# A change to a kernel

A Trainium2 kernel in Tile for eight cores. Each change is traced through the code before it is run; then its result is given, and at the end why.

## The inputs

From the reference program:

~~~python
D_MODEL = 1024
BATCH = 1
SEQ = 2048
DEPTH = 1
CHUNK = 64
PLE_DIM = 256
CONV_WIDTH = D_MODEL // 2
CONV_GROUPS = 8
CONV_K = 3
RWKV_WIDTH = D_MODEL - CONV_WIDTH
RWKV_HEAD = 64
RWKV_HEADS = RWKV_WIDTH // RWKV_HEAD
DECAY_LORA = 64
AICL_LORA = 64
GATE_LORA = 128
D_FF = 2816
FFN_CONV_K = 3
NORM_EPS = 1e-6
GN_EPS = 64e-5
RWKV_COLS = 3 * RWKV_WIDTH + DECAY_LORA + AICL_LORA + GATE_LORA
IN_COLS = 3 * CONV_WIDTH + RWKV_COLS
kernel_name = "hymba_shortconv_rwkv7_convffn_ple"
_drawn_inputs = setup_float32
def setup_float32(seed: int = 0) -> dict:
    key = jax.random.key(0)
    ks = jax.random.split(key, 32)
    n = lambda k, shape, scale: jax.random.normal(k, shape, jnp.float32) * scale
    gain = lambda k, shape: 1.0 + 0.02 * jax.random.normal(k, shape, jnp.float32)
    L = DEPTH
    return {
        "x": n(ks[0], (BATCH, SEQ, D_MODEL), 1.0),
        "p": n(ks[1], (DEPTH, BATCH, SEQ, PLE_DIM), 1.0),
        "mix_norm_g": gain(ks[2], (L, D_MODEL)),
        "w_in": n(ks[3], (L, D_MODEL, IN_COLS), D_MODEL ** -0.5),
        "conv_mix_w": n(ks[4], (L, CONV_K, CONV_WIDTH), CONV_K ** -0.5),
        "rwkv_mu": jax.random.uniform(ks[5], (L, RWKV_COLS), jnp.float32),
        "rwkv_w0": jax.random.uniform(ks[6], (L, RWKV_WIDTH), jnp.float32, -4.0, 1.0),
        "rwkv_w_up": n(ks[7], (L, DECAY_LORA, RWKV_WIDTH), 0.1 * DECAY_LORA ** -0.5),
        "rwkv_a0": n(ks[8], (L, RWKV_WIDTH), 0.5),
        "rwkv_a_up": n(ks[9], (L, AICL_LORA, RWKV_WIDTH), 0.5 * AICL_LORA ** -0.5),
        "rwkv_g_up": n(ks[10], (L, GATE_LORA, RWKV_WIDTH), GATE_LORA ** -0.5),
        "rwkv_k_k": 0.85 + n(ks[11], (L, RWKV_WIDTH), 0.05),
        "rwkv_k_a": 1.0 + n(ks[12], (L, RWKV_WIDTH), 0.05),
        "rwkv_r_k": n(ks[13], (L, RWKV_HEADS, RWKV_HEAD), 0.1),
        "rwkv_gn_w": gain(ks[14], (L, RWKV_WIDTH)),
        "rwkv_gn_b": n(ks[15], (L, RWKV_WIDTH), 0.02),
        "w_out": n(ks[16], (L, D_MODEL, D_MODEL), D_MODEL ** -0.5),
        "ffn_norm_g": gain(ks[17], (L, D_MODEL)),
        "ffn_w_up": n(ks[18], (L, D_MODEL, 2 * D_FF), D_MODEL ** -0.5),
        "ffn_conv_w": n(ks[19], (L, FFN_CONV_K, 2 * D_FF), FFN_CONV_K ** -0.5),
        "ffn_conv_b": n(ks[20], (L, 2 * D_FF), 0.02),
        "ffn_w_down": n(ks[21], (L, D_FF, D_MODEL), D_FF ** -0.5),
        "ple_w_proj": n(ks[22], (L, PLE_DIM, D_MODEL), PLE_DIM ** -0.5),
        "ple_norm_g": gain(ks[23], (L, D_MODEL)),
        "ple_gate_norm_g": gain(ks[24], (L, D_MODEL)),
        "ple_w_gate": n(ks[25], (L, D_MODEL, D_MODEL), D_MODEL ** -0.5),
        "final_norm_g": gain(ks[26], (D_MODEL,)),
    }
def setup_float32(seed=0):
    import zlib
    import numpy as np
    out = dict(_drawn_inputs(seed))
    spreads = {}
    factors = {'rwkv_w_up': 8.0,
     'rwkv_k_k': 7.025,
     'rwkv_k_a': 3.366,
     'rwkv_gn_w': 8.0,
     'rwkv_gn_b': 8.0,
     'ffn_norm_g': 4.933,
     'ffn_conv_b': 4.942,
     'ple_norm_g': 64.0,
     'ple_gate_norm_g': 64.0,
     'final_norm_g': 7.856}
    for name, (base, spread) in spreads.items():
        noise = np.random.default_rng([zlib.crc32(name.encode()), seed]).standard_normal(out[name].shape)
        drawn = base * np.exp(spread * noise) if base else spread * noise
        out[name] = __import__('jax').numpy.asarray(drawn.astype(out[name].dtype))
    for name, factor in factors.items():
        out[name] = (out[name] * factor).astype(out[name].dtype)
    return out
def setup_inputs():
    return {k: jnp.asarray(v).astype(jnp.bfloat16) for k, v in setup_float32(0).items()}
~~~

## The kernel

This version passes the check below. Parts that the changes do not touch are left out, as marked.

~~~python
import numpy as np
import concourse.bass as bass
import concourse.tile as tile
from concourse import mybir
from concourse.libnrt import ArmIdentity
from concourse.kernels.custom_comms.operand import get_peer_info
F32 = mybir.dt.float32
F16 = mybir.dt.float16
BF = mybir.dt.bfloat16
AF = mybir.ActivationFunctionType
OP = mybir.AluOpType
KAP = 0.5 * float(np.exp(-0.5))
EPS = 1e-6
# ... lines 14 to 17 left out
def _consts():
    i = np.arange(128)
    ident = (i[:, None] == i[None, :]).astype(np.float32)
# ... lines 21 to 31 left out
    ii = (q[:, None] == t[None, :]).astype(np.float32)
# ... lines 33 to 38 left out
def _to_rank0():
# ... lines 40 to 42 left out
    for a in arms:
        me = a.logical % 8
# ... lines 45 to 48 left out
def kernel(tc, ins, outs):
    nc = tc.nc
    V, S, G, PE, SY = nc.vector, nc.scalar, nc.gpsimd, nc.tensor, nc.sync
# ... lines 52 to 54 left out
    pid = SY.partition_id()
    pid_v = V.partition_id()
    grp = [list(range(8))]
    cpool = tc.alloc_tile_pool(name="const", bufs=1)
    wpool = tc.alloc_tile_pool(name="wts", bufs=13)
    ppool = tc.alloc_tile_pool(name="pers", bufs=1)
    psum = tc.alloc_tile_pool(name="ps", bufs=4, space=bass.MemoryType.PSUM)
    psum2 = tc.alloc_tile_pool(name="ps2", bufs=2, space=bass.MemoryType.PSUM)
    psum3 = tc.alloc_tile_pool(name="ps3", bufs=2, space=bass.MemoryType.PSUM)
    def ps(dt=F32):
        if dt == F32:
            return psum.tile([128, 512], F32, name="ps", tag="ps")
        return psum.tile([128, 1024], dt, name="ps16", tag="ps")
    def pc2(dt=F32):
        return psum2.tile([128, 512 if dt == F32 else 1024], dt, name="pc", tag="pc")
    def pcv(dt=F32):
        return psum3.tile([128, 512 if dt == F32 else 1024], dt, name="pv", tag="pv")
    x_in, x_d = ins["x"], None
    rpool = tc.alloc_tile_pool(name="rwkv", bufs=1)
    nh = cpool.tile([128, 4], F32, name="nh")
# ... lines 75 to 85 left out
    for _ in range(30):
        PE.matmul(pz[:, 0:256], lhsT=zw[:, 0:128], rhs=zw[:], start=True, stop=True)
    g_mix = rpool.tile([128, 1024], BF, name="g_mix", tag="Kb")
    S.dma_start(out=g_mix[:], in_=ins["mix_norm_g"][0, :].partition_broadcast(128))
    xt = ppool.tile([128, 2, 1024], BF, name="xt", tag="xt")
    xh = rpool.tile([2, 1024], BF, name="xh", tag="bon")
    V.memset(xh[:], 0.0)
    row0 = SY.snap(pid * 256)
    for tt in range(2):
# ... lines 95 to 98 left out
    S.dma_start(out=cst[:, 0:128], in_=cdram[:, 0:128])
    ident = cst[:, 0:128]
# ... lines 101 to 104 left out
    ii = cst[:, 896:960]
# ... lines 106 to 115 left out
        (eng or S).dma_start(out=t[:], in_=ap.partition_broadcast(128))
# ... lines 117 to 123 left out
        G.dma_start(out=prow[r:r + n, :], in_=ins[nm][0, :].rearrange("(n p) -> n p", p=128))
# ... lines 125 to 135 left out
    pt = ppool.tile([128, 2, 256], BF, name="pt")
# ... lines 137 to 141 left out
    def late_loads():
        G.dma_start(out=gup[:], in_=ins["rwkv_g_up"][0])
        G.dma_start(out=pt[:], in_=ins["p"][0, 0].rearrange("(t q) d -> q t d", q=128))
        G.dma_start(out=frow[0:88, 0, :], in_=ins["ffn_conv_w"][0, 0:2, :].rearrange("j c -> (j c)").rearrange("(n p) -> n p", p=128))
        G.dma_start(out=crow[:], in_=ins["conv_mix_w"][0].rearrange("j c -> (j c)").rearrange("(n p) -> n p", p=128))
        G.dma_start(out=frow[0:44, 1, :], in_=ins["ffn_conv_w"][0, 2, :].rearrange("(n p) -> n p", p=128))
        G.dma_start(out=frow[44:88, 1, :], in_=ins["ffn_conv_b"][0, :].rearrange("(n p) -> n p", p=128))
        return gbc("g_ple", ins["ple_norm_g"][0, :], eng=G), gbc("g_ffn", ins["ffn_norm_g"][0, :], eng=G)
    def wload(src, kk, pool=None, after=None):
        t = (pool or wpool).tile([128, 2048], BF, name="w", tag="w")
        if after is not None:
            G.tensor_copy(t[0:2, 0:1], after[:, 0:1])
        v = t[:].rearrange("p (k c) -> p k c", k=kk)
        SY.dma_start(out=v, in_=src)
# ... lines 156 to 170 left out
    wo = [wload(w_o[:, 2 * i:2 * i + 2, :], 2) for i in range(4)]
    w_u = ins["ffn_w_up"][0].rearrange("(ko p) c -> p ko c", p=128)
    junk = ppool.tile([128, 1024], BF, name="junk")
    def rstd_of(ss, n, tag):
        ms = ppool.tile([128, n], F32, name="ms_" + tag)
        V.tensor_scalar(ms[:], ss, 1.0 / 1024.0, EPS, OP.mult, OP.add)
        rs = ppool.tile([128, n], F32, name="rs_" + tag)
        G.tensor_tensor(rs[:], ms[:], nh[:, 0:n], OP.pow)
        return rs
    hT = rpool.tile([128, 8, 258], F16, name="hT")
    ss0 = ppool.tile([128, 3], F32, name="ss0")
# ... lines 182 to 210 stand in the diff
    prt = ps(BF)
    identb = cpool.tile([128, 128], BF, name="identb")
    V.tensor_copy(identb[:], ident)
    PE.transpose(prt[:, 0:42], prow[:], identb[0:42, 0:42])
    par = cpool.tile([128, 64], F32, name="par")
    V.tensor_copy(par[:, 0:42], prt[:, 0:42])
    omu = cpool.tile([128, 14], F32, name="omu")
    V.tensor_scalar(omu[:], par[:, 0:14], -1.0, 1.0, OP.mult, OP.add)
    def pc(nm, i):
        return par[:, off[nm] + i:off[nm] + i + 1]
    hw0 = cpool.tile([128, 8], F32, name="hw0")
    V.tensor_scalar_mul(hw0[:], par[:, off["rwkv_w0"]:off["rwkv_w0"] + 8], 0.5)
    V.tensor_scalar_mul(hw0[:, 4:8], hw0[:, 4:8], -1.0)
    hka = cpool.tile([128, 8], F32, name="hka")
    V.tensor_scalar_mul(hka[:, 0:4], par[:, off["rwkv_k_a"]:off["rwkv_k_a"] + 4], -0.5)
    V.tensor_scalar(hka[:, 4:8], hka[:, 0:4], 1.0, None, OP.add)
# ... lines 227 to 231 left out
    def late_consts():
        fp = ps(BF)
        PE.transpose(fp[:, 0:12], crow[:], identb[0:12, 0:12])
        V.tensor_copy(cw[:], fp[:, 0:12])
        for i in range(2):
            fp = ps(BF)
            PE.transpose(fp[:, 0:88], frow[:, i, :], identb[0:88, 0:88])
            V.tensor_copy(fpar[:, 88 * i:88 * i + 88], fp[:, 0:88])
        V.tensor_scalar_mul(fv[:, :, 22:44], fv[:, :, 22:44], ASC)
        for j in range(4):
            V.tensor_scalar_mul(blkr[:, j, :], blk, pc("rk", j))
# ... lines 243 to 245 left out
    def proj(w, n, pool=ps):
        p_ = pool()
        for ko in range(8):
            PE.matmul(p_[:, 0:258], lhsT=w[n // 2][:, ko, (n % 2) * 128:(n % 2) * 128 + 128], rhs=hT[:, ko, :], start=ko == 0, stop=ko == 7)
        return p_
    zs = rpool.tile([128, 14, 256], F16, name="zs")
    tmpz = tc.alloc_tile_pool(name="tmpz", bufs=3)
    dpool = tc.alloc_tile_pool(name="dtmp", bufs=2)
    def lerp(p_, m):
        t0 = tmpz.tile([128, 256], F16, name="t0")
        S.activation(t0[:], p_[:, 2:258], AF.Copy, scale=omu[:, m:m + 1])
        V.scalar_tensor_tensor(zs[:, m, :], p_[:, 1:257], par[:, m:m + 1], t0[:], OP.mult, OP.add)
# ... lines 258 to 275 left out
    AR = rpool.tile([128, 2, 4, 256], BF, name="AR", tag="AR")
# ... lines 277 to 282 left out
    yT = rpool.tile([128, 8, 256], F16, name="yT")
# ... lines 284 to 289 left out
        p_ = pc2()
# ... lines 291 to 299 left out
    def key(j):
        V.tensor_scalar_mul(kkr[:, j, :], zs[:, 4 + j, :], pc("rwkv_k_k", j))
        V.tensor_tensor(sq[:, j, :], kkr[:, j, :], kkr[:, j, :], OP.mult)
    def decay_in():
        for w in range(2):
            p_ = pc2()
            PE.matmul(p_[:], lhsT=tw[:, 128 * w:128 * w + 128], rhs=wup[:], start=True, stop=True)
            S.activation(thw[:, w, :], p_[:], AF.Tanh, scale=0.5)
    def a_in(jj):
        p_ = pcv()
        for q in range(2):
            j = 2 * jj + q
            PE.matmul(p_[:, 256 * q:256 * q + 256], lhsT=aup[:, 128 * j:128 * j + 128], rhs=zs[:, 12, :], start=True, stop=True)
        return p_
    def gatea(jj, pa):
        for q in range(2):
            j = 2 * jj + q
            S.activation(tha[:, j, :], pa[:, 256 * q:256 * q + 256], AF.Tanh, scale=-0.5, bias=hw0[:, 4 + j:5 + j])
    def decays(j):
        p_ = cumsum(j)
        S.activation(ep[:, j, :, :], p_, AF.Exp, scale=-KAP)
        S.activation(em[:, j, :, :], p_[:, :, 1:65], AF.Exp, scale=KAP)
    def prep_a(j):
        f_ = dpool.tile([128, 256], F16, name="f_")
        S.activation(f_[:], tha[:, j, :], AF.Identity, scale=hka[:, j:j + 1], bias=hka[:, 4 + j:5 + j])
        G.tensor_tensor(k2[:, j, :], f_[:], zs[:, 4 + j, :], OP.mult)
        G.tensor_tensor(v3(Kh[:, j, :]), v3(k2[:, j, :]), em[:, j, :, :], OP.mult)
        G.tensor_copy(dcol[:, j, :], ep[:, j, :, 64])
    def prep_r(j):
        V.tensor_tensor(v3(AR[:, 0, j, :]), v3(kkr[:, j, :]), ep[:, j, :, 0:64], OP.mult)
        V.tensor_tensor(v3(AR[:, 1, j, :]), v3(zs[:, j, :]), ep[:, j, :, 1:65], OP.mult)
    def prep_b(j):
        a_ = dpool.tile([128, 256], F16, name="a_", tag="a_")
        V.scalar_tensor_tensor(a_[:], tha[:, j, :], 1.0, kkr[:, j, :], OP.subtract, OP.mult)
        V.tensor_tensor(nb[:, j, :], r2[j // 2][:, 256 * (j % 2):256 * (j % 2) + 256], a_[:], OP.mult)
        V.tensor_tensor(v3(Bh[:, j, :]), v3(nb[:, j, :]), em[:, j, :, :], OP.mult)
    lerp(proj(wl, 0), 12)
    S.activation(tw[0:64, :], zs[0:64, 12, :], AF.Tanh)
    lerp(proj(wl, 1), 13)
    p_ = proj(wk, 0)
# ... lines 340 to 344 left out
    key(1)
    decays(0)
    decays(1)
    gatea(0, pa[0])
    lerp(proj(wk, 2), 6)
    key(2)
    lerp(proj(wk, 3), 7)
# ... lines 352 to 357 stand in the diff
        for tt in range(2):
            PE.matmul(psq[:, 8 * tt + 2 * j:8 * tt + 2 * j + 2], lhsT=sq[:, j, 128 * tt:128 * tt + 128], rhs=pair, start=True, stop=True)
    V.reciprocal(rc[:], psq[:, 0:16])
    V.tensor_scalar_min(rhi[:], rc[:], 5e23)
    prep_r(0)
    lerp(proj(wr, 1), 1)
    r2 = [None] * 2
    def inv_norm(jj):
        r2[jj] = pcv()
        for q in range(2):
            for tt in range(2):
                expand(r2[jj][:, 256 * q + 128 * tt:256 * q + 128 * tt + 128], tt, 4 * jj + 2 * q)
# ... lines 370 to 375 left out
    prep_b(1)
    lerp(proj(wr, 2), 2)
    lerp(proj(wr, 3), 3)
    inv_norm(1)
    prep_a(2)
    prep_a(3)
    for j in (2, 3):
# ... lines 383 to 397 stand in the diff
            got = []
            for nm, w in (("cg", wc), ("cx", wx), ("cb", wb)):
                p_ = pcv()
                for ko in range(8):
                    PE.matmul(p_[:, 0:258], lhsT=w[n // 2][:, ko, (n % 2) * 128:(n % 2) * 128 + 128], rhs=hT[:, ko, :], start=ko == 0, stop=ko == 7)
                    if ko == 7:
                        t = dpool.tile([128, 258], F16, name=nm, bufs=3)
                        S.copy(t[:], p_[:, 0:258])
                        got.append(t)
                    yield 1
            def finish(n=n, got=got):
                cg, cx, cb = got
                E = V if n == 3 else G
                E.tensor_tensor(cx[:], cx[:], cg[:], OP.mult)
                cv = dpool.tile([128, 256], F16, name="cv")
                E.tensor_scalar_mul(cv[:], cx[:, 2:258], cw[:, 8 + n:8 + n + 1])
                for sh in (1, 0):
                    cs_ = dpool.tile([128, 256], F16, name="cs")
                    E.tensor_scalar_mul(cs_[:], cx[:, sh:sh + 256], cw[:, 4 * sh + n:4 * sh + n + 1])
                    E.tensor_tensor(cv[:], cv[:], cs_[:], OP.add)
                E.tensor_tensor(yT[:, n, :], cb[:, 2:258], cv[:], OP.mult)
            later.append(finish)
    filler = conv_steps()
    def fill(n):
        for _ in range(n):
            if next(filler, 0) == 0:
                break
    def flush():
        while later:
            later.pop(0)()
    cnt = [0]
    def ev(dst, src):
        cnt[0] += 1
        (S.copy if cnt[0] % 2 else V.tensor_copy)(dst, src)
    HALF = (((0, 0), (1, 1)), ((1, 0), (0, 1)))
    def pairs():
        for hp in HALF:
            for hd in range(8):
                for w, c in hp:
                    yield w, hd, c, slice(64 * c, 64 * c + 64)
    X0 = rpool.tile([128, 16, 128], F16, name="X0", tag="Xa")
    Vp = rpool.tile([128, 16, 128], F16, name="Vp")
    G.memset(Vp[:, :, 0:64], 0.0)
# ... lines 441 to 447 left out
    TT = [rpool.tile([128, 16, 64], F16, name="TT%d" % i, tag="TT%d" % i) for i in range(2)]
# ... lines 449 to 451 left out
    def gram(jp, w):
        pe = [ps(), ps()]
        for c in range(2):
            sl = slice(64 * c, 64 * c + 64)
            tk = slice(128 * w + 64 * c, 128 * w + 64 * c + 64)
            for q in range(2):
                j = 2 * jp + q
                for e in range(2):
                    fs = slice(64 * e, 64 * e + 64)
                    PE.matmul(pe[e][sl, 256 * q:256 * q + 128], lhsT=Bh[fs, j, tk], rhs=AR[fs, :, j, tk], start=True, stop=True)
                for e in range(2):
                    fs = slice(64 * e, 64 * e + 64)
                    PE.matmul(pe[e][sl, 256 * q + 128:256 * q + 256], lhsT=Kh[fs, j, tk], rhs=AR[fs, :, j, tk], start=True, stop=True)
                for e in range(2):
                    fs = slice(64 * e, 64 * e + 64)
                    PE.matmul(pl[e][sl, 64 * (4 * w + j):64 * (4 * w + j) + 64], lhsT=AR[fs, 0, j, tk], rhs=Bh[fs, j, tk], start=True, stop=True)
        return pe
    masks = []
    def gram_out(jp, w, pe):
        for e in range(2):
            u0 = 8 * w + 4 * jp + e
            pv_ = pe[e][:].rearrange("p (u a t) -> p u a t", u=2, a=4)
            n = 4 * jp + 2 * w + e
            V.tensor_tensor(GM[:, u0:u0 + 3:2, 0::2, :], pv_[:, :, 0::2, :], m4(mask[:, 0:64]), OP.mult)
            S.copy(stg[:, n, :, :, :], pv_[:, :, 1::2, :])
            masks.append((u0, stg[:, n, :, :, :]))
    def tokmaj(srct, dst, dt, idn, ev):
        p_ = ps(dt)
        for w in range(2):
# ... lines 481 to 503 stand in the diff
        G.tensor_tensor(v3(Bb[:, j, :]), v3(nb[:, j, :]), ec_[:], OP.mult)
        G.tensor_tensor(v3(Kb[:, j, :]), v3(k2[:, j, :]), ec_[:], OP.mult)
    dgt = [rpool.tile([128, 2, 8, 64], F16, name="dg0", tag="kkr"), rpool.tile([128, 2, 8, 64], F16, name="dg1", tag="ec")]
    dg = [dgt[c4 // 2][:, c4 % 2, :, :] for c4 in range(4)]
    for c4 in range(4):
        G.tensor_tensor(dg[c4].rearrange("p (j e) k -> p j (e k)", e=2),
                        ident.rearrange("p (o t) -> p o t", o=1).broadcast_to([128, 4, 128]),
                        dcol[:, :, c4:c4 + 1].broadcast_to([128, 4, 128]), OP.mult)
    for n, (u0, sv) in enumerate(masks):
# ... lines 513 to 519 stand in the diff
            for j in range(4):
                PE.matmul(p_[:, 128 * j:128 * j + 128], lhsT=zs[:, 8 + j, 128 * w:128 * w + 128], rhs=cen, start=True, stop=True)
            S.copy(Vt[:, 8 * w:8 * w + 8, :], p_[:].rearrange("p (u k) -> p u k", k=64))
    def akv():
        pu = [ps(), ps()]
        for w, hd, c, sl in pairs():
            u = 8 * w + hd
            PE.matmul(pu[w][sl, 64 * hd:64 * hd + 64], lhsT=GM[sl, u, 2, :], rhs=Vt[sl, u, :], start=True, stop=True)
        for w in range(2):
            S.copy(X0[:, 8 * w:8 * w + 8, 64:128], pu[w][:].rearrange("p (u k) -> p u k", k=64))
# ... lines 530 to 537 stand in the diff
        Tc, Tn = TT[(lv - 1) % 2], TT[lv % 2]
        def pt_of(sl, u):
            return GM[sl, u, 0, :] if lv == 1 else PTc[sl, u, :]
        pp = [ps(), ps()]
        for w, hd, c, sl in pairs():
            u = 8 * w + hd
            PE.matmul(pp[w][sl, 64 * hd:64 * hd + 64], lhsT=pt_of(sl, u), rhs=Pc[sl, u, :], start=True, stop=True)
        for w in range(2):
            (V.tensor_copy if w else S.copy)(fl(Pn, w), pp[w][:])
        if lv < 5:
            pq = [ps(), ps()]
            for w, hd, c, sl in pairs():
                u = 8 * w + hd
                PE.matmul(pq[w][sl, 64 * hd:64 * hd + 64], lhsT=Pc[sl, u, :], rhs=pt_of(sl, u), start=True, stop=True)
# ... lines 552 to 562 stand in the diff
        for w, hd, c, sl in pairs():
            u = 8 * w + hd
            PE.matmul(pT_[w][sl, 64 * hd:64 * hd + 64], lhsT=Pn[sl, u, :], rhs=Tc[sl, u, :], start=False, stop=lv == 5,
                      skip_group_check=True)
        for w in range(2):
            (V.tensor_copy if w else S.copy)(fl(Tn, w), pT_[w][:])
    Tf = TT[1]
    RH = rpool.tile([128, 3, 8, 64], F16, name="RH", tag="PTb")
    pr = {}
    def rh_add(c4, lt, rt, last):
        sl = slice(64 * (c4 % 2), 64 * (c4 % 2) + 64)
        for hd in range(8):
            u = 8 * (c4 // 2) + hd
            PE.matmul(pr[c4][:, 64 * hd:64 * hd + 64], lhsT=lt[sl, u, :], rhs=rt[sl, u, :], start=False,
                      stop=last and hd == 7, skip_group_check=True)
    def rh_start(c4, pool):
# ... lines 579 to 584 stand in the diff
    for g in range(2):
        px_ = [ps(), ps()]
        for hp in HALF:
            for i in range(4):
                for w, c in hp:
                    u = 8 * w + 4 * g + i
                    sl = slice(64 * c, 64 * c + 64)
                    PE.matmul(px_[w][sl, 128 * i:128 * i + 128], lhsT=Tf[sl, u, :], rhs=X0[sl, u, :], start=True, stop=True)
# ... lines 593 to 595 left out
    for g in range(2):
        ov = pt1[g][0:64, :].rearrange("p (h f) -> p h f", h=4)
        PE.matmul(ov[:, :, 0:64], lhsT=isum[:, 0:64], rhs=dg[0][:, 4 * g:4 * g + 4, :], start=True, stop=False, skip_group_check=True)
        for i in range(4):
            hd = 4 * g + i
            PE.matmul(ov[:, i, 64:128], lhsT=Kt[0:64, hd, :], rhs=Vt[0:64, hd, :], start=False, stop=False, skip_group_check=True)
    for g in range(2):
        ov = pt1[g][0:64, :].rearrange("p (h f) -> p h f", h=4)
        for i in range(4):
            hd = 4 * g + i
            PE.matmul(ov[:, i, :], lhsT=Bt[0:64, hd, :], rhs=X[0:64, hd, :], start=False, stop=i == 3, skip_group_check=True)
        ev(T[1][0:64, 4 * g:4 * g + 4, :].rearrange("p a b -> p (a b)"), pt1[g][0:64, :])
    for c4 in (1, 2, 3):
        if c4 == 3:
            rh_start(3, ps)
        rh_add(c4, X, Bt, True)
        ev(RH[:, c4 - 1, :, :].rearrange("p a b -> p (a b)"), pr[c4][:])
    for c4 in (2, 3):
        for g in range(2):
            p_ = ps()
            for i in range(4):
# ... lines 617 to 622 stand in the diff
        for i in range(4):
            hd = 4 * g + i
            for q in range(2):
                PE.matmul(p_[0:64, 128 * i + 64 * q:128 * i + 64 * q + 64], lhsT=T[3][:, hd, 64 * q:64 * q + 64],
                          rhs=RH[:, 2, hd, :], start=True, stop=True)
        ev(snd[:, 4 * g:4 * g + 4, :, :].rearrange("p a b c -> p (a b c)"), p_[0:64, :])
    order1.__exit__(None, None, None)
    rcv_ = rpool.tile([64, 9, 1024], F16, name="rcv", tag="rcv")
    rcv = rcv_[:, 1:9, :]
    with tc.collective(replica_groups=grp, shared_outs=[rcv], sems=1) as cc:
        inc = cc.remote_dma_broadcast_einops(rcv, snd[:].rearrange("p a b c -> p (a b c)"), remote_sem=cc.sems[0],
                                             repeat="R p f -> S p R f")
        cc.wait_inc(cc.sems[0], inc, acquire=[rcv])
# ... lines 636 to 638 left out
    pT = ppool.tile([128, 2, 2, 128], BF, name="pT")
    p_ = pcv(BF)
    for tt in range(2):
        for k in range(2):
            PE.transpose(p_[:, (2 * tt + k) * 128:(2 * tt + k + 1) * 128], pt[:, tt, 128 * k:128 * k + 128], identb[:])
    S.copy(pT[:].rearrange("p a b c -> p (a b c)"), p_[:, 0:512])
    FO = rpool.tile([128, 8, 256], F16, name="FO", tag="Xa")
    F0 = rpool.tile([128, 3, 8, 64], F16, name="F0", tag="Pb")
    for w in range(2):
        pf = [ps(), ps()]
        for e in range(2):
            for c in range(2):
                PE.matmul(pf[c][:].rearrange("p (h t) -> p h t", t=64)[:, e::2, :], lhsT=sel[e],
                          rhs=AR[:, 1, :, 128 * w + 64 * c:128 * w + 64 * c + 64], start=e == 0, stop=False, skip_group_check=True)
        for lt, gi in ((Vp, 3), (X, 1)):
            for hd in range(8):
                u = 8 * w + hd
                for c in range(2):
                    sl = slice(64 * c, 64 * c + 64)
                    PE.matmul(pf[c][:, 64 * hd:64 * hd + 64], lhsT=lt[sl, u, :], rhs=GM[sl, u, gi, :], start=False,
                              stop=lt is X and hd == 7, skip_group_check=True)
# ... lines 660 to 664 left out
    for c4 in (1, 2, 3):
        p_ = ps()
        for hd in range(8):
            PE.matmul(p_[:, 64 * hd:64 * hd + 64], lhsT=T[c4][:, hd, :], rhs=F0[:, c4 - 1, hd, :], start=True, stop=True)
        ev(FO[:, :, 64 * c4:64 * c4 + 64], p_[:].rearrange("p (h t) -> p h t", h=8))
    g1 = rpool.tile([128, 4, 256], F16, name="g1", tag="Bb")
    g2 = rpool.tile([128, 4, 256], F16, name="g2", tag="Kb")
    def gate_bonus(j):
        p_ = ps()
        PE.matmul(p_[:, 0:256], lhsT=gup[:, 128 * j:128 * j + 128], rhs=sg[:], start=True, stop=True)
        PE.matmul(p_[:, 256:512], lhsT=blkr[:, j, :], rhs=bon[:, j, :], start=True, stop=True)
        return p_
# ... lines 677 to 695 stand in the diff
            for i in range(4):
                hd = 4 * g2_ + i
                o_ = p_[0:64, 64 * i:64 * i + 64]
                PE.matmul(o_, lhsT=rv[:, r_, hd, 1, :], rhs=ident[0:64, 0:64], start=True, stop=r_ == 0)
                if r_ > 0:
# ... lines 701 to 716 stand in the diff
        pO.append(p_)
        for q in range(2):
            for e in range(2):
# ... lines 720 to 725 stand in the diff
        S.activation(osq[:], pO[jj][:], AF.Square)
        for q in range(2):
            for tt in range(2):
                PE.matmul(pvc[:, 8 * tt + 4 * jj + 2 * q:8 * tt + 4 * jj + 2 * q + 2], lhsT=osq[:, 256 * q + 128 * tt:256 * q + 128 * tt + 128],
# ... lines 730 to 740 stand in the diff
        on = dpool.tile([128, 512], F16, name="on")
# ... lines 742 to 768 stand in the diff
            for hh in range(2):
# ... lines 770 to 777 stand in the diff
    e_ = ppool.tile([128, 2, 1024], F16, name="e_", tag="xt")
    ssp = ppool.tile([128, 4], F32, name="ssp")
    ssq = ppool.tile([128, 2], F32, name="ssq")
    def ple_mm(tt):
        got = []
        for hh in range(2):
            p_ = pcv()
            for k in range(2):
                PE.matmul(p_[:], lhsT=pT[:, tt, k, :], rhs=wppv[:, k, 512 * hh:512 * hh + 512], start=k == 0, stop=k == 1)
            got.append(p_)
        return got
    def ple_out(tt, got):
        for hh in range(2):
# ... lines 791 to 805 stand in the diff
    hm = ppool.tile([2, 1024], F16, name="hm")
    V.tensor_copy(hm[:], hal[:, bass.ds(pid_v, 1), :].rearrange("p o f -> p (o f)"))
    dpool.release()
    tmpz.release()
    rpool.release()
    fpool = tc.alloc_tile_pool(name="ffn", bufs=1, reuse_waits="tile")
    w2pool = tc.alloc_tile_pool(name="wts2", bufs=11, reuse_waits="tile")
    tpool = tc.alloc_tile_pool(name="ftmp", bufs=3, reuse_waits="tile")
    g_gate = gbc("g_gate", ins["ple_gate_norm_g"][0, :], fpool, G)
    g_fin = gbc("g_fin", ins["final_norm_g"][:], fpool, G)
    hr2 = fpool.tile([128, 2, 1024], BF, name="hr2")
    def ple_end():
        sspv = ssp[:].rearrange("p (a b) -> p a b", b=2)
        V.tensor_tensor(ssq[:], sspv[:, :, 0], sspv[:, :, 1], OP.add)
        rse = rstd_of(ssq[:], 2, "ple")
        for tt in range(2):
            V.tensor_scalar(e_[:, tt, :], e_[:, tt, :], rse[:, tt:tt + 1], 0.5, OP.mult, OP.mult)
    act = fpool.tile([128, 22, 256], F16, name="act")
    cyc = [0]
    def pany():
        cyc[0] += 1
        return ((ps, pc2, ps, pcv) if ch < 10 else (ps, pcv, ps))[cyc[0] % (4 if ch < 10 else 3)]()
    def up_mm(w, base, p_, c0, c1):
        for ko in range(8):
            PE.matmul(p_[:, c0:c1], lhsT=w[:, ko, base:base + 128], rhs=hT2[:, ko, c0:c1], start=ko == 0, stop=ko == 7)
    def up_post(p_, n):
        cvt = tpool.tile([128, 256], F32, name="cvt")
        S.activation(cvt[:], p_[:, 2:258], AF.Identity, scale=fv[:, 2, n:n + 1], bias=fv[:, 3, n:n + 1])
        V.scalar_tensor_tensor(cvt[:], p_[:, 1:257], fv[:, 1, n:n + 1], cvt[:], OP.mult, OP.add)
        V.scalar_tensor_tensor(cvt[:], p_[:, 0:256], fv[:, 0, n:n + 1], cvt[:], OP.mult, OP.add)
        return cvt
    def glu(n, gt, vl):
        sl_ = tpool.tile([128, 256], F16, name="sl_")
        S.activation(sl_[:], gt[:], AF.Silu)
        G.tensor_tensor(act[:, n, :], sl_[:], vl[:], OP.mult)
    for ch in range(11):
        w1 = wload(w_u[:, :, 256 * ch:256 * ch + 256], 8)
        w2 = wload(w_u[:, :, 2816 + 256 * ch:2816 + 256 * ch + 256], 8)
        if ch == 0:
            early = []
            for q in range(2):
                for w in (w1, w2):
                    p_ = (pc2 if q == 0 else ps)()
                    up_mm(w, 128 * q, p_, 2, 258)
                    early.append(p_)
            p_ = ps(F16)
            for k in range(8):
                PE.transpose(p_[:, 2 * k:2 * k + 2], hm[:, 128 * k:128 * k + 128], ident[0:2, 0:2])
            V.tensor_copy(hT2[:, :, 0:2], p_[:, 0:16].rearrange("p (a b) -> p a b", a=8))
# ... lines 855 to 858 left out
        for q in range(2):
            n = 2 * ch + q
            tiles = []
            for i, w in enumerate((w1, w2)):
                p_ = early[2 * q + i] if ch == 0 else pany()
                up_mm(w, 128 * q, p_, 0, 2 if ch == 0 else 258)
                tiles.append(up_post(p_, 22 * i + n))
# ... lines 866 to 871 left out
    ob = fpool.tile([128, 2, 1024], BF, name="ob")
# ... lines 873 to 879 left out
    def down(tt, hh, k0, k1):
        for k in range(k0, k1):
            PE.matmul(pd[tt][hh][:], lhsT=act[:, k, 128 * tt:128 * tt + 128], rhs=wd[k // 2][:, k % 2, halves(hh)],
                      start=k == 0, stop=k == 21)
    def resid(tt, hh):
        xs = x1[:, tt, halves(hh)]
        V.scalar_tensor_tensor(xs, pd[tt][hh][:], 1.0 / ASC, xs, OP.mult, OP.add)
        V.tensor_tensor(hr2[:, tt, halves(hh)], xs, g_gate[:, halves(hh)], OP.mult)
        S.activation(junk[:, halves(hh)], xs, AF.Square, scale=1.0 / 16.0, accum_out=prg[:, tt, hh:hh + 1])
        if hh == 0:
            G.tensor_scalar(prg[:, tt, 0:1], prg[:, tt, 0:1], 4.0 * EPS, None, OP.add)
        else:
            G.tensor_tensor(hrs[:, tt, :], prg[:, tt, 0:1], prg[:, tt, 1:2], OP.add)
            G.tensor_tensor(hrs[:, tt, :], hrs[:, tt, :], nh[:, 0:1], OP.pow)
        G.tensor_tensor(xs, xs, e_[:, tt, halves(hh)], OP.add)
    def transposed(tt, hh):
        pt_ = ps(BF)
        for k in range(4):
            PE.transpose(pt_[:, k * 128:(k + 1) * 128], hr2[:, tt, 512 * hh + k * 128:512 * hh + (k + 1) * 128], identb[:])
        S.copy(hT3[:, tt, 4 * hh:4 * hh + 4, :], pt_[:, 0:512].rearrange("p (k t) -> p k t", k=4))
    def gate(tt, hh, p_, k0, k1):
        for k in range(k0, k1):
            PE.matmul(p_[:], lhsT=hT3[:, tt, k, :], rhs=wg[k // 2][:, k % 2, halves(hh)], start=k == 0, stop=k == 7)
    def gated(tt, hh, p_):
        th = tpool.tile([128, 512], F16, name="th")
        S.activation(th[:], p_[:], AF.Tanh, scale=hrs[:, tt, :])
        V.tensor_tensor(th[:], th[:], e_[:, tt, halves(hh)], OP.mult)
        xs = x1[:, tt, halves(hh)]
        V.tensor_tensor(xs, xs, th[:], OP.add)
    def finish(tt):
        for hh in range(2):
            xs = x1[:, tt, halves(hh)]
            S.activation(junk[:, halves(hh)], xs, AF.Square, scale=1.0 / 32.0, accum_out=pro[:, tt, hh:hh + 1])
            if hh == 0:
                G.tensor_scalar(pro[:, tt, 0:1], pro[:, tt, 0:1], EPS, None, OP.add)
            else:
                G.tensor_tensor(rso[:, tt, :], pro[:, tt, 0:1], pro[:, tt, 1:2], OP.add)
                G.tensor_tensor(rso[:, tt, :], rso[:, tt, :], nh[:, 0:1], OP.pow)
            V.tensor_tensor(xg[tt][:, halves(hh)], xs, g_fin[:, halves(hh)], OP.mult)
    route, bits = _to_rank0()
    arrivals = sum(bits[m] for m in range(1, 8))
# ... lines 921 to 942 stand in the diff
        down(1, hh, 0, 16)
    for hh in range(2):
        down(1, hh, 16, 22)
        resid(1, hh)
    pd[0] = [ps(), ps()]
    down(0, 0, 0, 12)
    transposed(1, 0)
    transposed(1, 1)
# ... lines 951 to 957 stand in the diff
        gate(1, hh, pg[hh], 0, 8)
        gated(1, hh, pg[hh])
    finish(1)
    down(0, 1, 0, 14)
    transposed(0, 0)
    down(0, 1, 14, 22)
    send(1)
    resid(0, 1)
    pg = [pcv(), pcv()]
# ... lines 967 to 970 left out
    for hh in range(2):
# ... lines 972 to 975 left out
    cc_ctx.__exit__(None, None, None)
# ... lines 977 to 983 left out
    ppool.release()
    wpool.release()
    cpool.release()
~~~

## The check

Each version is built for the chip and then run in the instruction-level simulator with its race detector on. The run must end, and the outputs must be finite and agree with the reference within bounds. A version can fail by a data race, a semaphore race, a deadlock, NaN or inf, wrong values, a read of memory that it has not written, or a refusal by the build. The simulator fills memory that was never written with NaN and refuses most reads of bytes that still belong to an earlier tile. Tile gives a tile its slot at its first write; tiles of one tag take their slots in the order in which the code first writes them, while other ready work may be reordered; a deadlock over slots is found when the kernel is built.

## Change 1, to the kernel above

~~~diff
--- before.py
+++ after.py
@@ -182,29 +182,26 @@
     V.memset(ss0[:], 0.0)
     hrow = rpool.tile([128, 3, 1024], F16, name="hrow", tag="PTa")
     xg = rpool.tile([128, 2, 1024], F16, name="xg", tag="GM")
-    rs0 = [None] * 3
-    for tt in range(3):
-        n = 128 if tt < 2 else 2
-        src = xt[:, tt, :] if tt < 2 else xh[:]
+    xgh = rpool.tile([2, 1024], F16, name="xgh", tag="AR")
+    srcs = [(128, xt[:, 0, :], xg[:, 0, :]), (128, xt[:, 1, :], xg[:, 1, :]), (2, xh[:], xgh[:])]
+    for tt, (n, src, g_) in enumerate(srcs):
         S.activation(junk[0:n, :], src, AF.Square, accum_out=ss0[0:n, tt:tt + 1])
-        if tt < 2:
-            V.tensor_tensor(xg[:, tt, :], src, g_mix[:], OP.mult)
-        rs0[tt] = rstd_of(ss0[:, tt:tt + 1], 1, "mix%d" % tt)
-    for tt in range(3):
-        n = 128 if tt < 2 else 2
-        if tt < 2:
-            V.tensor_scalar_mul(hrow[:, tt, :], xg[:, tt, :], rs0[tt][:, 0:1])
-        else:
-            V.scalar_tensor_tensor(hrow[0:n, tt, :], xh[:], rs0[tt][0:n, 0:1], g_mix[0:n, :], OP.mult, OP.mult)
+        V.tensor_tensor(g_, src, g_mix[0:n, :], OP.mult)
+    rs0, tp = [], []
+    for tt, (n, src, g_) in enumerate(srcs):
+        rs0.append(rstd_of(ss0[:, tt:tt + 1], 1, "mix%d" % tt))
+        if tt == 2:
+            S.copy(hT[:, 0:4, 130:258], tp[1][:, 0:512].rearrange("p (k t) -> p k t", k=4))
+            V.tensor_copy(hT[:, 4:8, 130:258], tp[1][:, 512:1024].rearrange("p (k t) -> p k t", k=4))
+        V.tensor_scalar_mul(hrow[0:n, tt, :], g_, rs0[tt][0:n, 0:1])
         pt_ = ps(F16)
+        tp.append(pt_)
         for k in range(8):
             PE.transpose(pt_[:, k * n:(k + 1) * n], hrow[0:n, tt, k * 128:(k + 1) * 128], ident[0:n, 0:n])
-        dst = hT[:, :, 2 + tt * 128:130 + tt * 128] if tt < 2 else hT[:, :, 0:2]
-        sv = pt_[:, 0:8 * n].rearrange("p (k t) -> p k t", k=8)
         if tt == 0:
-            S.copy(dst, sv)
-        else:
-            V.tensor_copy(dst, sv)
+            S.copy(hT[:, :, 2:130], pt_[:].rearrange("p (k t) -> p k t", k=8))
+        if tt == 2:
+            V.tensor_copy(hT[:, :, 0:2], pt_[:, 0:16].rearrange("p (k t) -> p k t", k=8))
     g_ple, g_ffn = late_loads()
     bln = cpool.tile([128, 1], F32, name="bln")
     V.memset(bln[:], GN_EPS)
@@ -352,6 +349,7 @@
     key(3)
     prep_a(0)
     prep_a(1)
+    late_consts()
     lerp(proj(wr, 0), 0)
     psq = pcv()
     for j in range(4):
@@ -383,15 +381,14 @@
         prep_r(j)
         prep_b(j)
     S.activation(tg[:], zs[:, 13, :], AF.Tanh, scale=0.5)
-    vraw = [dpool.tile([128, 258], F16, name="vr%d" % n, bufs=1) for n in range(4)]
+    vsh = [dpool.tile([128, 256], F16, name="vs%d" % n, bufs=1) for n in range(4)]
     for n in range(4):
         p_ = proj(wv, n)
-        S.copy(vraw[n][:], p_[:, 0:258])
+        S.activation(zs[:, 8 + n, :], p_[:, 2:258], AF.Copy, scale=omu[:, 8 + n:9 + n])
+        S.activation(vsh[n][:], p_[:, 1:257], AF.Copy, scale=par[:, 8 + n:9 + n])
     def mix_v():
         for n in range(4):
-            t0 = tmpz.tile([128, 256], F16, name="t0")
-            V.tensor_scalar_mul(t0[:], vraw[n][:, 2:258], omu[:, 8 + n:9 + n])
-            V.scalar_tensor_tensor(zs[:, 8 + n, :], vraw[n][:, 1:257], par[:, 8 + n:9 + n], t0[:], OP.mult, OP.add)
+            V.tensor_tensor(zs[:, 8 + n, :], zs[:, 8 + n, :], vsh[n][:], OP.add)
     later = []
     def conv_steps():
         for n in range(4):
@@ -481,23 +478,18 @@
             for j in range(4):
                 PE.transpose(p_[:, (4 * w + j) * 128:(4 * w + j + 1) * 128], srct[:, j, 128 * w:128 * w + 128], idn)
         ev(dst, p_[:].rearrange("p (u k) -> p u k", k=64))
-    ga = gram(0, 0)
-    gb = gram(0, 1)
-    fill(24)
-    gram_out(0, 0, ga)
-    gram_out(0, 1, gb)
-    ga = gram(1, 0)
-    gb = gram(1, 1)
-    gram_out(1, 0, ga)
-    gram_out(1, 1, gb)
+    for w in range(2):
+        gram_out(0, w, gram(0, w))
+    fill(8)
+    for w in range(2):
+        gram_out(1, w, gram(1, w))
     for e in range(2):
         V.tensor_tensor(P[0][:, e::2, :], pl[e][:].rearrange("p (u t) -> p u t", t=64), rpt(mlow, 8), OP.mult)
     for w in range(2):
         V.tensor_tensor(TT[0][:, 8 * w:8 * w + 8, :], GM[:, 8 * w:8 * w + 8, 0, :], ii.rearrange("p (o t) -> p o t", o=1).broadcast_to([128, 8, 64]), OP.add)
+    mix_v()
     fill(24)
     tokmaj(AR[:, 0, :, :], X0[:, :, 0:64], BF, identb[:], S.copy)
-    mix_v()
-    late_consts()
     for j in range(4):
         ec_ = dpool.tile([128, 4, 64], F32, name="ec_", tag="dc")
         G.tensor_tensor(ec_[:], em[:, j, :, :], dcol[:, j, :].rearrange("p (c o) -> p c o", o=1).broadcast_to([128, 4, 64]), OP.mult)
@@ -513,7 +505,6 @@
         G.tensor_tensor(GM[:, u0:u0 + 3:2, 1::2, :], sv, m4(mask[:, 64:128]), OP.mult)
     for j in range(4):
         G.tensor_tensor(bon[:, j, :], zs[:, j, :], k2[:, j, :], OP.mult)
-    flush()
     def vtok():
         for w in range(2):
             p_ = ps()
@@ -530,8 +521,6 @@
     def fl(t, w):
         return t[:, 8 * w:8 * w + 8, :].rearrange("p a b -> p (a b)")
     pT_ = [pc2(), pc2()]
-    for w in range(2):
-        PE.matmul(pT_[w][:], lhsT=ident, rhs=fl(TT[0], w), start=True, stop=False, skip_group_check=True)
     for lv in range(1, 6):
         Pc, Pn = P[(lv - 1) % 2], P[lv % 2]
         PTc, PTn = PT[(lv - 1) % 2], PT[lv % 2]
@@ -552,11 +541,15 @@
             for w in range(2):
                 (V.tensor_copy if w else S.copy)(fl(PTn, w), pq[w][:])
         if lv == 1:
+            for w in range(2):
+                PE.matmul(pT_[w][:], lhsT=ident, rhs=fl(TT[0], w), start=True, stop=False, skip_group_check=True)
             vtok()
+        fill(4)
         if lv == 2:
             akv()
             V.tensor_scalar(sg[:], tg[:], 0.5, 0.5, OP.mult, OP.add)
         if lv == 3:
+            flush()
             tokmaj(Bb, Bt[:], F16, ident, S.copy)
         if lv == 4:
             tokmaj(Kb, Kt[:], F16, ident, S.copy)
@@ -579,6 +572,8 @@
         pr[c4] = pool()
         PE.matmul(pr[c4][:], lhsT=isum, rhs=dg[c4], start=True, stop=False, skip_group_check=True)
         rh_add(c4, Vp, Kt, False)
+    fill(4)
+    flush()
     rh_start(1, pcv)
     rh_start(2, pcv)
     X = rpool.tile([128, 16, 128], F16, name="X", tag="Pa")
@@ -617,6 +612,8 @@
                 hd = 4 * g + i
                 PE.matmul(p_[0:64, 128 * i:128 * i + 128], lhsT=RH[:, c4 - 2, hd, :], rhs=T[c4 - 1][:, hd, :], start=True, stop=True)
             ev(T[c4][0:64, 4 * g:4 * g + 4, :].rearrange("p a b -> p (a b)"), p_[0:64, :])
+        fill(4)
+    flush()
     snd = rpool.tile([64, 8, 2, 64], F16, name="snd", tag="Bh")
     for g in range(2):
         p_ = ps()
@@ -677,19 +674,26 @@
     def gate_out(j, p_):
         b_ = dpool.tile([128, 256], F16, name="b_", tag="a_")
         V.tensor_tensor(b_[:], p_[:, 256:512], zs[:, 8 + j, :], OP.mult)
+        yield
         V.scalar_tensor_tensor(g2[:, j, :], b_[:], pc("rwkv_gn_b", j), p_[:, 0:256], OP.add, OP.mult)
-        S.activation(g1[:, j, :], p_[:, 0:256], AF.Copy, scale=pc("rwkv_gn_w", j))
+        yield
     po = [[None] * 2 for _ in range(2)]
-    def po_start(tt, hs=(0, 1)):
-        for hh in hs:
+    def po_start(tt):
+        for hh in range(2):
             po[tt][hh] = ps()
             PE.matmul(po[tt][hh][:], lhsT=identb[:], rhs=xt[:, tt, 512 * hh:512 * hh + 512], start=True, stop=False)
-            for k in range(4):
-                PE.matmul(po[tt][hh][:], lhsT=yT[:, k, 128 * tt:128 * tt + 128], rhs=wo[k // 2][:, k % 2, 512 * hh:512 * hh + 512],
-                          start=False, stop=False)
+            po_add(tt, hh, (0, 1, 2))
+    def po_add(tt, hh, ks):
+        for k in ks:
+            PE.matmul(po[tt][hh][:], lhsT=yT[:, k, 128 * tt:128 * tt + 128], rhs=wo[k // 2][:, k % 2, 512 * hh:512 * hh + 512],
+                      start=False, stop=False)
     gp = [gate_bonus(j) for j in range(4)]
     Mall = rpool.tile([64, 8, 8, 64], F16, name="Mall", tag="PP")
-    V.memset(Mall[:, 0, :, :], 0.0)
+    G.memset(Mall[:, 0, :, :], 0.0)
+    MI = rpool.tile([128, 8, 64], F16, name="MI", tag="TT0")
+    for hd in range(8):
+        G.tensor_copy(MI[64:128, hd, :], ii[64:128, :])
+    bonus = (None for j in range(4) for _ in gate_out(j, gp[j]))
     for r_ in range(7):
         for g2_ in range(2):
             p_ = pc2()
@@ -701,16 +705,13 @@
                     PE.matmul(o_, lhsT=rv[:, r_, hd, 0, :], rhs=Mall[:, r_, hd, :], start=False, stop=True)
             dst = Mall[:, r_ + 1, 4 * g2_:4 * g2_ + 4, :].rearrange("p a b -> p (a b)")
             (S.copy if g2_ else V.tensor_copy)(dst, p_[0:64, 0:256])
-        fill(4)
+        fill(2)
+        next(bonus, 0)
         if r_ < 4:
-            gate_out(r_, gp[r_])
+            S.activation(g1[:, r_, :], gp[r_][:, 0:256], AF.Copy, scale=pc("rwkv_gn_w", r_))
     warm_act(AF.Sqrt, Mall[0:64, 5, 0, 0:1])
-    fill(200)
-    flush()
-    MI = rpool.tile([128, 8, 64], F16, name="MI", tag="TT0")
-    for hd in range(8):
-        G.tensor_copy(MI[64:128, hd, :], ii[64:128, :])
     V.tensor_copy(MI[0:64, :, :], Mall[:, bass.ds(pid_v, 1), :, :].rearrange("p o a b -> p (o a) b"))
+    fill(10)
     pO, lnv = [], []
     for jj in range(2):
         p_ = pc2()
@@ -720,6 +721,9 @@
                 hd = 4 * jj + 2 * q + e
                 PE.matmul(p_[64 * e:64 * e + 64, 256 * q:256 * q + 256], lhsT=MI[:, hd, :], rhs=FO[:, hd, :], start=True, stop=True)
     ogt = rpool.tile([128, 2, 512], F32, name="ogt", tag="Pa")
+    fill(8)
+    for _ in bonus:
+        pass
     pvc = pcv()
     for jj in range(2):
         osq = dpool.tile([128, 512], BF, name="osq", tag="dc")
@@ -730,11 +734,12 @@
                           rhs=pair, start=True, stop=True)
         V.tensor_tensor(ogt[:, jj, :], pO[jj][:], g1[:, 2 * jj:2 * jj + 2, :].rearrange("p a b -> p (a b)"), OP.mult)
     S.activation(rc[:], pvc[:, 0:16], AF.Sqrt, scale=1.0 / 128.0, bias=bln[:, 0:1])
-    po_start(1, (0,))
+    flush()
+    po_start(1)
     V.reciprocal(rc[:], rc[:])
     V.tensor_copy(rhi[:], rc[:])
     for jj in range(2):
-        p_ = (pcv, ps)[jj]()
+        p_ = pcv()
         for q in range(2):
             for tt in range(2):
                 expand(p_[:, 256 * q + 128 * tt:256 * q + 128 * tt + 128], tt, 4 * jj + 2 * q)
@@ -742,27 +747,26 @@
         V.tensor_tensor(on[:], ogt[:, jj, :], p_[:], OP.mult)
         gg2 = g2[:, 2 * jj:2 * jj + 2, :].rearrange("p a b -> p (a b)")
         V.tensor_tensor(yT[:, 4 + 2 * jj:6 + 2 * jj, :].rearrange("p a b -> p (a b)"), on[:], gg2, OP.add)
-    po_start(1, (1,))
     po_start(0)
+    for tt in (1, 0):
+        for hh in range(2):
+            po_add(tt, hh, (3,))
     warm_act(AF.Silu, rc[:, 0:1])
     x1 = ppool.tile([128, 2, 1024], F32, name="x1")
     hal = rpool.tile([2, 9, 1024], F16, name="hal", tag="rcv")
     G.memset(hal[:, 0, :], 0.0)
     def halves(i):
         return slice(512 * i, 512 * i + 512)
-    def rstd2(pr, tag):
-        ssd = ppool.tile([128, 1], F32, name="sd_" + tag)
-        V.tensor_tensor(ssd[:], pr[:, 0:1], pr[:, 1:2], OP.add)
-        return rstd_of(ssd[:], 1, tag)
     pr1 = ppool.tile([128, 2, 2], F32, name="pr1")
     hT2 = ppool.tile([128, 8, 258], F16, name="hT2")
     hr1 = rpool.tile([128, 2, 1024], F16, name="hr1", tag="GM")
-    def norm_transpose(tt, xs, rs, g, hr, hT_):
+    rs1 = ppool.tile([128, 2, 1], F32, name="rs1")
+    def norm_transpose(tt, hT_):
         pt_ = [pc2(F16), pc2(F16)]
         for hh in range(2):
-            V.scalar_tensor_tensor(hr[:, tt, halves(hh)], xs[hh], rs[:, 0:1], g[:, halves(hh)], OP.mult, OP.mult)
+            V.tensor_scalar_mul(hr1[:, tt, halves(hh)], hr1[:, tt, halves(hh)], rs1[:, tt, :])
             for k in range(4):
-                PE.transpose(pt_[hh][:, k * 128:(k + 1) * 128], hr[:, tt, 512 * hh + k * 128:512 * hh + (k + 1) * 128], ident)
+                PE.transpose(pt_[hh][:, k * 128:(k + 1) * 128], hr1[:, tt, 512 * hh + k * 128:512 * hh + (k + 1) * 128], ident)
             S.copy(hT_[:, 4 * hh:4 * hh + 4, :], pt_[hh][:, 0:512].rearrange("p (k t) -> p k t", k=4))
     def rwkv_half(tt):
         for kk in range(2):
@@ -770,8 +774,13 @@
                 for k in (2 * kk, 2 * kk + 1):
                     PE.matmul(po[tt][hh][:], lhsT=yT[:, 4 + k, 128 * tt:128 * tt + 128], rhs=wo[2 + k // 2][:, k % 2, halves(hh)],
                               start=False, stop=k == 3)
+    def norm_in(tt):
         for hh in range(2):
-            S.activation(junk[:, halves(hh)], po[tt][hh][:], AF.Square, accum_out=pr1[:, tt, hh:hh + 1])
+            S.activation(junk[:, halves(hh)], po[tt][hh][:], AF.Square, scale=1.0 / 32.0, accum_out=pr1[:, tt, hh:hh + 1])
+            V.tensor_tensor(hr1[:, tt, halves(hh)], po[tt][hh][:], g_ffn[:, halves(hh)], OP.mult)
+        G.tensor_scalar(pr1[:, tt, 0:1], pr1[:, tt, 0:1], EPS, None, OP.add)
+        G.tensor_tensor(rs1[:, tt, :], pr1[:, tt, 0:1], pr1[:, tt, 1:2], OP.add)
+        G.tensor_tensor(rs1[:, tt, :], rs1[:, tt, :], nh[:, 0:1], OP.pow)
     def copy_x1(tt):
         for hh in range(2):
             (S.copy if hh else V.tensor_copy)(x1[:, tt, halves(hh)], po[tt][hh][:])
@@ -791,15 +800,15 @@
             S.activation(junk[:, 0:512], got[hh][:], AF.Square, accum_out=ssp[:, 2 * tt + hh:2 * tt + hh + 1])
             V.tensor_tensor(e_[:, tt, 512 * hh:512 * hh + 512], got[hh][:], g_ple[:, 512 * hh:512 * hh + 512], OP.mult)
     rwkv_half(1)
-    rs1 = rstd2(pr1[:, 1, :], "f1")
+    norm_in(1)
     rwkv_half(0)
     pp_ = ple_mm(0)
-    norm_transpose(1, [po[1][0][:], po[1][1][:]], rs1, g_ffn, hr1, hT2[:, :, 130:258])
+    norm_transpose(1, hT2[:, :, 130:258])
     with tc.collective(replica_groups=grp, shared_outs=[hal[:, 1:9, :]], sems=1) as cc:
         inc = cc.remote_dma_broadcast_einops(hal[:, 1:9, :], hr1[126:128, 1, :], remote_sem=cc.sems[0], repeat="R p f -> S p R f")
         cc.wait_inc(cc.sems[0], inc, acquire=[hal[:, 1:9, :]])
-    rs0 = rstd2(pr1[:, 0, :], "f0")
-    norm_transpose(0, [po[0][0][:], po[0][1][:]], rs0, g_ffn, hr1, hT2[:, :, 2:130])
+    norm_in(0)
+    norm_transpose(0, hT2[:, :, 2:130])
     copy_x1(1)
     copy_x1(0)
     ple_out(0, pp_)
@@ -921,22 +930,25 @@
     gat = [fpool.tile([128, 7, 1024], BF, name="gat%d" % tt) for tt in range(2)]
     def store(tt, r0, r1, src, c0=0, c1=1024):
         SY.dma_start(out=outv[:, r0:r1, tt, c0:c1], in_=src, cond=pid < 1, bounds_check="skip_entire_dma")
+    def cuts(tt):
+        n = 512 if tt else 256
+        return [slice(c, c + n) for c in range(0, 1024, n)]
     def send(tt):
         g_ = gat[tt]
-        for hh in range(2):
-            V.tensor_scalar_mul(ob[:, tt, halves(hh)], xg[tt][:, halves(hh)], rso[:, tt, :])
+        for cs in cuts(tt):
+            V.tensor_scalar_mul(ob[:, tt, cs], xg[tt][:, cs], rso[:, tt, :])
         store(tt, 0, 1, ob[:, tt:tt + 1, :])
         for arm in tc.SwitchCoreId([ET.Pool], n=ARMS):
             me, peer = route[int(arm)]
-            for hh in range(2):
+            for i, cs in enumerate(cuts(tt)):
+                sem = cc.sems[i if tt else 2 + i]
                 if me == 0:
-                    cc.wait_inc(cc.sems[2 * tt + hh], arrivals, acquire=[g_[:, :, halves(hh)]])
+                    cc.wait_inc(sem, arrivals, acquire=[g_[:, :, cs]])
                 else:
-                    cc.remote_dma(g_[:, me - 1, halves(hh)], ob[:, tt, halves(hh)], remote_sem=cc.sems[2 * tt + hh],
-                                  pid=peer.peer_pid, routing_id=peer.peer_routing_id, dma_engine_mask=peer.peer_dma_mask)
-        for hh in range(2):
-            for q0, q1 in ((0, 4), (4, 7)):
-                store(tt, q0 + 1, q1 + 1, g_[:, q0:q1, halves(hh)], 512 * hh, 512 * hh + 512)
+                    cc.remote_dma(g_[:, me - 1, cs], ob[:, tt, cs], remote_sem=sem, pid=peer.peer_pid,
+                                  routing_id=peer.peer_routing_id, dma_engine_mask=peer.peer_dma_mask)
+        for cs in cuts(tt):
+            store(tt, 1, 8, g_[:, :, cs], cs.start, cs.stop)
     rso = fpool.tile([128, 2, 1], F32, name="rso")
     xg = [wpool.tile([128, 1024], F32, name="w", tag="w") for _ in range(2)]
     for hh in range(2):
@@ -951,7 +963,7 @@
     down(0, 0, 12, 22)
     resid(0, 0)
     pg = [pc2(), pc2()]
-    cc_ctx = tc.collective(replica_groups=grp, shared_outs=[g_[:] for g_ in gat], sems=4)
+    cc_ctx = tc.collective(replica_groups=grp, shared_outs=[g_[:] for g_ in gat], sems=6)
     cc = cc_ctx.__enter__()
     cc.wait_entry_barrier(synchronizes=[g_[:] for g_ in gat])
     for hh in range(2):
~~~

### Trace

1. Hunks in order.
 - Mix norm: new `xgh` (tag "AR"), list `tp`, `hT` evacuations split between S and V.
 - `late_consts()` moved before `lerp(proj(wr, 0), 0)`.
 - V path: `vsh` replaces `vraw`, and `zs[:, 8+n]` is written by S and then added in place.
 - Gram: pairs issued one at a time, `fill(8)` between; `mix_v()` earlier, before `fill(24)`.
 - One `flush()` removed; the pT_ identity matmuls moved into lv 1; `fill(4)` each level; `flush()` at lv 3.
 - `fill(4); flush()` before `rh_start(1, pcv)`; `fill(4)` per c4 in (2, 3), then `flush()`.
 - `gate_out` becomes a generator; `po_start` takes k 0..2 and `po_add` k 3; Mall memset and MI copies on G.
 - Chain loop: `fill(2)`; `fill(200)` and its `flush()` removed; `fill(10)`, `fill(8)`, later `flush()`.
 - pcv for both expand tiles; `norm_in`, `rs1`, in-place `hr1`.
 - Output: `cuts`, 6 semaphores.

2. Mix norm. Does any `hT` column go unwritten? tt=0 writes 2:130; at tt=2, before the third `ps`, `tp[1]` is copied into ko 0:4 and 4:8 of 130:258; tt=2 then writes 0:2. All 258 columns are covered. Three `ps` tiles fit four slots. `xgh` is 2048 bytes per partition against AR's 2*4*256*2 = 4096, so the tag does not grow; its last reader is the tt=2 scaling, and `AR` is first written by `prep_r(0)`, later in the code. The S and V reads of `tp[1]` are in one bank, which Tile serialises.

3. `late_consts`. Are its inputs there? `crow` and `frow` are loaded in `late_loads()`, called earlier, and `identb` and `par` are written earlier. `blk`, `cw` and `fv` come from unprinted lines, but the function is defined above its new call. Its `ps` tiles are each evacuated at once.

4. `vsh`. The S copies write `zs[:, 8 + n, :]` and `vsh[n]` for n = 0..3; `mix_v` adds them. The readers `vtok` (lv 1) and `gate_out` come after `mix_v()`. A per-partition scale on a Copy is the form `lerp` uses. The sum is (1-mu)*z plus mu*z shifted, as before.

5. Gram slots. `gram(0, 0)` takes two `ps`, `gram_out` reads them; the next takes two more. Four slots suffice. The staged copies in `stg` keep index n = 4*jp+2*w+e: 0..7, each once, as the four calls still cover every (jp, w).

6. pT_. `PE.matmul(pT_[w][:], lhsT=ident, ..., start=True` now comes at lv 1, before the accumulating `start=False` matmuls of that level. The rhs `TT[0]` is first overwritten at lv 2 (Tn = TT[0]). The start therefore still precedes the sums.

7. The filler, counted as the generator runs. For each n there are 3 names times 8 ko, hence 24 `yield 1`; `later.append(finish)` stands after the 24th yield, so it executes only on the next `next(filler, 0)`. Totals:
 - `fill(8)`: 8. `fill(24)`: 32. Finish 0 is appended on call 25.
 - lv 1..5, `fill(4)` at loop level: 36, 40, 44, 48, 52. The lv 3 `flush()` at 44 runs finish 0. Finish 1 is appended on call 49.
 - `fill(4)` before `rh_start`: 56, then `flush()` runs finish 1.
 - c4 = 2, 3: 60, 64. That `flush()` finds nothing.
 - Chain, r_ = 0..6, 2 each: 66, 68, 70, 72, 74, 76, 78. Finish 2 is appended on call 73.
 - `fill(10)`: 88. `fill(8)`: 96.
 After 96 calls all 4*24 yields are used, and the generator is suspended at the last yield of n = 3. Appending finish 3 needs call 97. No printed `fill` follows.

8. Does anything make call 97? The removed `fill(200)` did exactly that. `flush()` only pops `later`, which then holds finish 2. Unprinted lines could hold another `fill`; none is shown. The printed counts do land on tile boundaries where pcv is needed elsewhere: 56 before the two `rh_start(…, pcv)`, 64 before the `pT` tile, 88 and 96 before `pvc`. That agrees with 96 being the whole of it.

9. What follows for `yT`. Only finish(n) writes `yT[:, n, :]` for n < 4: `E.tensor_tensor(yT[:, n, :], cb[:, 2:258], cv[:], OP.mult)`. With finish 3 absent, `yT[:, 3, :]` has no writer; the other writes are rows 4:8. `po_add(tt, hh, (3,))` then runs `lhsT=yT[:, k, 128 * tt:128 * tt + 128]` with k = 3 for all four `po` tiles. `yT` is allocated without a shared tag, in `rpool`, whose bytes date from the kernel's start. These matmuls read F16 columns that were never written, 128 each, which the simulator holds as NaN.

10. Other slots. The cg, cx and cb tags have three buffers; n = 3 reuses n = 0's, read by finish 0, already traced at 44. The last of `gp`'s four `ps` is held until `for _ in bonus` drains the eighth yield (seven are taken in the chain), before `po_start(1)` asks for `ps`. `pvc`, then two expand tiles in pcv: the second expand tile takes `pvc`'s slot, whose last reader is the Sqrt. This closes.

11. MI and Mall. MI (tag TT0) reuses TT[0], last read as Tc at lv 5; G fills partitions 64:128 and V 0:64. G touches SBUF only, in keeping with the Trainium skill's PSUM page on GpSimd.

12. `norm_in`. The input of each Square is scaled by 1/32, so the two halves sum to the mean square; EPS goes onto half 0 once. `rs1` is that sum to the power `nh`. `hr1` is written from one PSUM and one SBUF input, then scaled in place before the transposes and the broadcast. Values agree with the old formula.

13. Output semaphores. tt=1 uses `cc.sems[0..1]`, tt=0 uses 2..5, in all 6, each met by one wait for `arrivals`. The slices are 512 and 256 wide and cover 1024; `store(tt, 1, 8, ...)` has 7 rows against `gat`'s 7. No sharing.

14. Weighing. One fault stands: call 97 never comes, the fourth conv finish is dropped, and `po_add` with k = 3 reads an unwritten quarter of the conv half of `yT`. It holds on every schedule, unless an unprinted line pulls the filler once more. The read precedes any NaN in the outputs, so the forecast is a read of never-written memory, with NaN as the nearest other way for it to be reported.

Verdict before the run: it reads memory that it has not written, or goes out of bounds (chance of passing: 17 in 100).

### Result

The version read memory that it had not written, or went out of bounds.

~~~text
concourse.bass_interp.WorkerFailure: Worker process crashed during simulation: 1 (exit code 1), 2 (exit code 1), 3 (exit code 1), 4 (exit code 1), 5 (exit code 1), 6 (exit code 1), 7 (exit code 1), 8 (exit code 1)
Worker 1 raised RuntimeError: Attempt to read data for sbuf tensor yT_344 (id: 82) accessed memory that's uninitialized
(The other workers' errors are in this exception's `raised`, and on stderr.)
~~~

## Trying a fix

Steps 7 to 9 found this fault. Worker 1's message names `yT_344`; 344 and id 82 are labels, not counts. The 96 requested yields leave `finish` for n = 3 unappended. A repair can supply resume 97 before the last `flush()`; `fill(9)` does so without moving any earlier matmul.

~~~diff
--- before.py
+++ after.py
@@ -722,5 +722,5 @@
                 PE.matmul(p_[64 * e:64 * e + 64, 256 * q:256 * q + 256], lhsT=MI[:, hd, :], rhs=FO[:, hd, :], start=True, stop=True)
     ogt = rpool.tile([128, 2, 512], F32, name="ogt", tag="Pa")
-    fill(8)
+    fill(9)
     for _ in bonus:
         pass
~~~

Resume 97 only appends `finish` for n = 3 and ends the generator, so it takes no PSUM slot. The next `flush()` then runs finishes 2 and 3 before `po_start(1)` and every `po_add` read `yT[:, 0:4, :]`. The count is exact. The remaining risk is a fault in the later norm or in the six-semaphore output that the early stop hid; the trace of both closes, so a pass is likely. Chance of passing: 84 in 100.

The patched version passed the check.

The run confirms that the 97th pull is enough to clear the check. The patched version was not run on a chip. The patch cures the fault: finish 3 now runs in the `flush()` before `po_start(1)`, so the missing writes exist. It adds no ordering beyond that and gives up no part of the change. Raising `fill(10)` to `fill(11)` would also bring the count to 97, with one matmul moved ahead of the `pO` tiles.

## Why change 1 failed

The rule is Python's, read from the code: a generator runs past a `yield` only when it is pulled again, so work placed after a block's last `yield` waits for one pull more. Before the change, `fill(200)` ran the generator to its end ahead of `flush()`, whatever the exact count.

A chip would be harmed too (not run): the fourth conv block is never finished there either, and whatever bytes lie in that row would enter the output projection.

The trace in hindsight. Step 7 decided it, with step 9 following the missing finish to its reader.

Step 8 rested on left-out lines, which might have held another fill; the message names `yT` but no row of it, and the patched version, which differs by one pull alone, passed. Together they settle that the 97th pull had not come before the read. Step 3 also leaned on unprinted definitions of `cw`, `fv` and `blk`; the pass of the patched version bears it out. Step 14 left NaN as another way of reporting; the message shows that the uninitialized read stopped the run first.

To carry over. When a change replaces a drain such as `fill(200)` by counted pulls of a Python generator, count the pulls against the yields, and check whether work placed after a block's last `yield` needs one pull more before the final `flush()`.
